# A change to a kernel

A Trainium2 kernel in Tile. Each change is traced through the code before it is run; then its result is given, and at the end why.

## The inputs

From the reference program:

~~~python
D_MODEL = 1024
BATCH = 1
SEQ = 1024
DEPTH = 2
N_A = DEPTH // 2
N_B = DEPTH - N_A
HEAD_DIM = 64
MIX_WIDTH = D_MODEL
MEM_HEADS = 4
MEM_WIDTH = MEM_HEADS * HEAD_DIM
MEM_LEN = 256
CONV_CH = MIX_WIDTH - MEM_WIDTH
CONV_K = 3
NSA_HEADS = CONV_CH // HEAD_DIM
NSA_KV_GROUPS = 2
NSA_HPG = NSA_HEADS // NSA_KV_GROUPS
N_BRANCH = 3
NSA_Q_WIDTH = NSA_HEADS * HEAD_DIM
NSA_GATE_WIDTH = NSA_HEADS * N_BRANCH
CMP_LEN = 32
CMP_STRIDE = 16
CMP_HIDDEN = 256
SEL_BLOCK = 64
SEL_TOPK = 16
N_LOCAL_SEL = 2
WINDOW = 512
Q_BLOCK = 128
REL_BUCKETS = 32
REL_MAX_DIST = 1024
FF_DIM = 4 * D_MODEL
EPS = 1e-6
NEG = -1e30
FORCE_SCORE = 1e4
kernel_name = "yoco_shortconv_nsa_hybrid"
_drawn_inputs = setup_inputs
def setup_inputs(seed: int = 0) -> dict:
    key = jax.random.key(seed)
    ks = jax.random.split(key, 22)
    def nrm(k, shape, scale):
        return jax.random.normal(k, shape, jnp.float32) * scale
    def gain(k, shape):
        return 1.0 + 0.1 * jax.random.normal(k, shape, jnp.float32)
    a_in = 3 * CONV_CH + MEM_WIDTH
    b_in = NSA_Q_WIDTH + NSA_GATE_WIDTH + MEM_WIDTH
    return {
        "x": nrm(ks[0], (BATCH, SEQ, D_MODEL), 1.0),
        "mem": nrm(ks[1], (BATCH, MEM_LEN, D_MODEL), 1.0),
        "mix_norm": gain(ks[2], (DEPTH, D_MODEL)),
        "a_w_in": nrm(ks[3], (N_A, D_MODEL, a_in), D_MODEL ** -0.5),
        "a_conv_w": nrm(ks[4], (N_A, CONV_K, CONV_CH), CONV_K ** -0.5),
        "b_w_in": nrm(ks[5], (N_B, D_MODEL, b_in), D_MODEL ** -0.5),
        "b_q_gain": gain(ks[6], (N_B, HEAD_DIM)),
        "kv_norm": gain(ks[7], (D_MODEL,)),
        "w_kv_shared": nrm(ks[8], (D_MODEL, 6 * NSA_KV_GROUPS * HEAD_DIM), D_MODEL ** -0.5),
        "k_gain": gain(ks[9], (N_BRANCH, HEAD_DIM)),
        "cmp_pos": nrm(ks[10], (2, CMP_LEN, HEAD_DIM), 0.1),
        "cmp_w1": nrm(ks[11], (2, CMP_LEN * HEAD_DIM, CMP_HIDDEN), (CMP_LEN * HEAD_DIM) ** -0.5),
        "cmp_w2": nrm(ks[12], (2, CMP_HIDDEN, HEAD_DIM), CMP_HIDDEN ** -0.5),
        "rel_bias": nrm(ks[13], (REL_BUCKETS, NSA_HEADS), 0.5),
        "mem_norm": gain(ks[14], (D_MODEL,)),
        "mem_w_kv": nrm(ks[15], (DEPTH, D_MODEL, 2 * MEM_WIDTH), D_MODEL ** -0.5),
        "mem_q_gain": gain(ks[16], (DEPTH, HEAD_DIM)),
        "mem_k_gain": gain(ks[17], (DEPTH, HEAD_DIM)),
        "w_out": nrm(ks[18], (DEPTH, MIX_WIDTH, D_MODEL), MIX_WIDTH ** -0.5),
        "mlp_norm": gain(ks[19], (DEPTH, D_MODEL)),
        "w_up": nrm(ks[20], (DEPTH, D_MODEL, FF_DIM), D_MODEL ** -0.5),
        "w_down": nrm(ks[21], (DEPTH, FF_DIM, D_MODEL), FF_DIM ** -0.5),
    }
def setup_inputs(seed=0):
    import zlib
    import numpy as np
    out = dict(_drawn_inputs(seed))
    spreads = {}
    factors = {'b_q_gain': 8.0,
     'kv_norm': 3.485,
     'k_gain': 8.0,
     'cmp_pos': 3.876,
     'mem_norm': 7.456,
     'mem_q_gain': 8.0,
     'mem_k_gain': 8.0}
    for name, (base, spread) in spreads.items():
        noise = np.random.default_rng([zlib.crc32(name.encode()), seed]).standard_normal(out[name].shape)
        drawn = base * np.exp(spread * noise) if base else spread * noise
        out[name] = __import__('jax').numpy.asarray(drawn.astype(out[name].dtype))
    for name, factor in factors.items():
        out[name] = (out[name] * factor).astype(out[name].dtype)
    return out
~~~

## The kernel

This version passes the check below. Parts that the changes do not touch are left out, as marked.

~~~python
import heapq
import math
from contextlib import ExitStack
import concourse.bass as bass
import concourse.tile as tile
from concourse import mybir
from concourse._compat import with_exitstack
F32 = mybir.dt.float32
F32R = mybir.dt.float32r
AF = mybir.ActivationFunctionType
OP = mybir.AluOpType
AX = mybir.AxisListType
S, D = 1024, 1024
ORDER = 'uUKccccMddddqQ', 'uUKccccMddddQq'
P2 = [0, 0, 1, 0, 5, 1, 2, 2, 2, 1, 1, 2, 0, 1]
# ... lines 16 to 21 stand in the diff
SS, SW, PT, MMB, LG, TR, WB, TM, RR, MS = 4, 4, 2, 3, 2, 2, 3, 5, 5, 3
CH = 512
KT = D // 128
HD = 64
EPS = 1e-6
BIG = 2.0 ** 100
N_STRIP, N_WSTRIP, N_CSTRIP = 1024, 128, 120
XA = N_STRIP + 127
XB = N_WSTRIP + 127
NY = 127
XC = 16 * NY
WP = XA + XB
# ... lines 34 to 43 left out
class Issue:
    HOP = 0.2
    def __init__(self):
        self.now = 0.0
        self.held = {e: [] for e in "AVP"}
        self.threads = []
    def pe(self, cost):
        self.now += cost
    def chain(self, *ops, at=None):
        t = self.now if at is None else max(at, self.now)
        t += self.HOP
        for engine, cost in ops:
            held = self.held[engine]
            while held and held[0][1] < self.now:
                held.pop(0)
            i = 0
            while i < len(held) and held[i][0] < t + cost:
                t = max(t, held[i][1])
                i += 1
            t += cost
            held.insert(i, (t - cost, t))
            t += self.HOP
        return t
# ... lines 67 to 70 left out
    def run(self, main):
        last = [main, 0.0, False]
# ... lines 73 to 99 left out
def mmc(n):
    return (n if n >= 256 else 4 * n) / 2400
def vc(n):
    return 0.07 + n / 960
def ac(n):
    return 0.2 + n / 1200
@with_exitstack
def trunk(ctx: ExitStack, tc: tile.TileContext, a, out):
    nc = tc.nc
    consts = ctx.enter_context(tc.tile_pool(name="consts", bufs=1))
    lo = ctx.enter_context(tc.tile_pool(name="lo", bufs=1))
    sb = ctx.enter_context(tc.tile_pool(name="sb", bufs=1))
    psum = ctx.enter_context(tc.tile_pool(name="psum", bufs=1, space=bass.MemoryType.PSUM))
    dram = ctx.enter_context(tc.tile_pool(name="dram", bufs=1, space=bass.MemoryType.DRAM))
    def home(tag):
        return lo if tag in ("ks", "kw", "qs", "ptH", "ptL") else sb
    V, ACT, POOL, PE, DMA, LD = nc.vector, nc.scalar, nc.gpsimd, nc.tensor, nc.sync, nc.gpsimd
# ... lines 117 to 125 left out
    ACT.activation(half, half, AF.Copy, scale=ones)
# ... lines 127 to 138 left out
    def scratch(name, shape, dt=F32):
        return dram.tile(shape, dt, name=name)
# ... lines 141 to 151 left out
    mkd = [[scratch(f"mkd{l}_{t}", [128, 2, 256]) for t in range(2)] for l in range(2)]
# ... lines 153 to 156 left out
    iss = Issue()
    chain, spawn = iss.chain, iss.spawn
    def tmp(name="tmp"):
        return sb.tile([128, CH], F32, name=name, tag="tmp", bufs=TM)
    class Banks:
        def __init__(self, tag, n):
            self.tag, self.n, self.free = tag, n, [0.0] * n
        def get(self):
            yield lambda: bool(self.free)
            yield heapq.heappop(self.free)
            return psum.tile([128, 512], F32, name=self.tag, tag=self.tag, bufs=self.n)
        def put(self, t):
            heapq.heappush(self.free, t)
    class Room:
        def __init__(self, tag, n, shape):
            self.tag, self.n, self.shape = tag, n, shape
        def get(self, shape=None, dt=F32, keep=0):
            yield lambda: self.left > keep
            self.left -= 1
            return self.tile(shape, dt)
        def tile(self, shape=None, dt=F32):
            return sb.tile(shape or self.shape, dt, name=self.tag, tag=self.tag, bufs=self.n)
        def put(self, k=1):
            self.left += k
    def room(tag, n, shape):
        r = Room(tag, n, shape)
        r.left = n
        return r
    raws = room("raw", 2, [128, 2, CH])
    sss, sws = room("ss", SS, [128, 1088]), room("sw", SW, [128, 640])
    evs = room("ev", 2, [128, 256])
    mm, lgb, trb, pvb = Banks("mm", MMB), Banks("lg", LG), Banks("tr", TR), Banks("pv", 1)
    class Flag:
        def __init__(self, t=None):
            self.t = t
        def wait(self):
            yield lambda: self.t is not None
            yield self.t
    def split(src, H, L):
        ACT.activation(H, src, AF.Copy)
        V.tensor_tensor(L, src, f(H), op=OP.subtract)
    def three(ps, wH, wL, xH, xL, start, stop):
        PE.matmul(ps, wH, xH, start=start, stop=False)
# ... lines 200 to 220 stand in the diff
            split_done[n] = (H, L, chain(("A", ac(w)), ("V", vc(w)), at=t))
# ... lines 222 to 229 stand in the diff
    class Tiles(list):
        pass
    def dense(n, hs, evac, is_late=False, nk=KT, ntok=CH):
        ps = yield from mm.get()
        for k in range(nk):
            if k % 4 == 0:
                H, L = yield from w_get(n + k // 4)
            yield lambda: len(hs) > k and hs[k] is not None
            yield hs[k][2]
            three(ps[:, :ntok], H[:, k % 4], L[:, k % 4], hs[k][0], hs[k][1], k == 0, k == nk - 1)
            iss.pe(3 * mmc(ntok))
        r = evac(ps)
        if is_late:
            late(r)
        else:
            mm.put(r if isinstance(r, float) else (yield from r))
    def token_r(sq, rhs, nv, scale, at, npart=128, ntok=CH):
        nt = ntok // 128
        yield at
        ps = yield from trb.get()
# ... lines 250 to 253 left out
        ms = sb.tile([128, 8], F32, name="ms", tag="ms", bufs=MS)
        V.tensor_scalar(ms[:, :nt * nv], ps[:, :nt * nv], scale, EPS, op0=OP.mult, op1=OP.add)
        r = sb.tile([128, 8], F32, name="r", tag="rr", bufs=RR)
        POOL.tensor_tensor(r[:, :nt * nv], ms[:, :nt * nv], half[:, :nt * nv], op=OP.pow)
        t = chain(("V", 0.1))
        trb.put(t)
        return r, chain(("P", 0.4 + 0.17 * nt * nv), at=t)
    def bcast_r(r, at, ntok=CH):
        nt = ntok // 128
        yield at
        ps = yield from trb.get()
# ... lines 265 to 268 left out
    R, Hs = {}, {}
    def x_norm(key, xs, ntok=CH):
        acc = (yield from raws.get())[:, 0]
        for k in range(KT):
            x, t = yield from xs(k)
            yield t
            if k == 0:
                ACT.activation(acc[:, :ntok], x, AF.Square)
                t = chain(("A", ac(ntok)))
            else:
                q = tmp("sq")
# ... lines 280 to 284 left out
    def row_r(key, acc, t, ntok=CH):
        r, t = yield from token_r(acc, ones, 1, 1.0 / D, t, ntok=ntok)
        raws.put()
        ps = yield from bcast_r(r, t, ntok)
        rs = sb.tile([128, CH], F32, name="rs", tag="rs", bufs=2)
# ... lines 290 to 292 left out
        R[key] = (rs, t)
    def p_tile(k):
        return (lo.tile([128, CH], F32R, name="pH", tag="pH", bufs=8),
                lo.tile([128, CH], F32R, name="pL", tag="pL", bufs=8))
    def q_tile(k=0):
        return (lo.tile([128, CH], F32R, name="qH", tag="qH", bufs=8),
                lo.tile([128, CH], F32R, name="qL", tag="qL", bufs=8))
    def s_tiles():
        res = []
        for tag, w, bufs in (("ks", 4, 1), ("kw", 4, 1), ("vs", 2, 1), ("vw", 2, 1), ("T", 2, 2), ("T", 2, 2)):
# ... lines 303 to 313 left out
    def late_norm(key, xs, g0, tiles):
# ... lines 315 to 318 left out
        for k in range(KT):
            x, t = yield from xs(k)
            yield t
            H, L = tiles(k)
# ... lines 323 to 332 left out
    def x_scale(key, xs, rkey, g0, tiles, ntok=CH, pace=0.6):
        hs = Hs[key]
        yield lambda: rkey in R
        rs, t = R.pop(rkey) if rkey[0] != "b" else R[rkey]
        yield t
        for k in range(KT):
            x, t = yield from xs(k)
            yield t
            h = tmp("h")
            V.scalar_tensor_tensor(h[:, :ntok], x, prm[:, g0 + k:g0 + k + 1], rs[:, :ntok],
                                   op0=OP.mult, op1=OP.mult)
            H, L = tiles(k)
            split(h[:, :ntok], H[:, :ntok], L[:, :ntok])
            t = chain(("V", vc(ntok)), ("A", ac(ntok)), ("V", vc(ntok)))
            hs.append((H[:, :ntok], L[:, :ntok], t))
            yield iss.now + pace
        getattr(xs, "close", int)()
    RQ = {}
    def halves(ps, gcol, n):
        H, L = (sb.tile([128, CH], F32R, name=x, tag="tmp", bufs=TM)[:, :n] for x in ("hnH", "hnL"))
        ACT.activation(H, ps, AF.Copy, scale=gcol)
        V.scalar_tensor_tensor(L, ps, gcol, f(H), op0=OP.mult, op1=OP.subtract)
        return H, L
    def gain_only(ps, gcol, dst, key, done, rkey):
        rq = yield from raws.get()
        raw, q = rq[:, 0], rq[:, 1]
        t = iss.now
        if rkey is not None:
            yield lambda: rkey in R
            V.tensor_tensor(raw, ps, R[rkey][0], op=OP.mult)
            ps, t = raw, chain(("V", vc(CH)), at=R[rkey][1])
        ACT.activation(q, ps, AF.Square)
        o = halves(ps, gcol, CH)
        for i in range(2):
            DMA.dma_start(dst[:, i], f(o[i]))
        t0 = chain(("A", ac(CH)), at=t)
        t = chain(("A", ac(CH)), ("V", vc(CH)), at=t)
        def rest():
            r, t1 = yield from token_r(q, ind2, 2, 1.0 / HD, t0)
            raws.put()
            rqt = sb.tile([128, 16], F32, name="rq", tag="rq", bufs=4)
            POOL.tensor_copy(rqt[:, :8], r)
            POOL.tensor_scalar(rqt[:, 8:], r, -1.0, None, op0=OP.mult)
            RQ[key] = rqt
            done.t = max(chain(("P", 0.4), at=t1), t + 2.5)
        spawn(rest())
        return t
    def v_rows(ps, dst):
        vt = sb.tile([128, 4, 128], F32R, name="vt", tag="tmp", bufs=TM)
        src = ps.rearrange("p (h d) -> p h d", d=64)
        ACT.activation(vt[:, :, :64], src, AF.Copy)
        V.tensor_tensor(vt[:, :, 64:], src, f(vt)[:, :, :64], op=OP.subtract)
        DMA.dma_start(dst, f(vt))
        return chain(("A", ac(256)), ("V", vc(256)))
    def bias_setup():
        tab = consts.tile([33, 12], F32, name="tab")
        DMA.dma_start(tab, a["table"])
        tabs = consts.tile([33, 2, 12], F32R, name="tabs")
        split(tab, tabs[:, 0], tabs[:, 1])
        for j in range(NRV // 512):
            oh = lo.tile([33, 512], F32, name="oh", tag="ptH", bufs=PT)
            DMA.dma_start(oh, a["onehot"][:, 512 * j:512 * (j + 1)])
            yield iss.now + 4
            ohr = lo.tile([33, 512], F32R, name="ohr", tag="ptL", bufs=PT)
            ACT.activation(ohr, oh, AF.Copy)
            yield chain(("A", ac(512)))
            ps = yield from lgb.get()
            for i in range(2):
                PE.matmul(ps[:12, :], tabs[:, i], ohr, start=(i == 0), stop=(i == 1))
            iss.pe(0.43)
            rvs = sb.tile([12, 512], F32, name="rvs", tag="tmp", bufs=TM)
            ACT.activation(rvs, ps[:12, :], AF.Copy)
            lgb.put(chain(("A", ac(512))))
            DMA.dma_start(rvd[:, 512 * j:512 * (j + 1)], rvs)
        yield iss.now + 5
        for h in range(12):
            dst = skd[h][0:128 * (WP + 1)].rearrange("(p w) -> p w", w=WP + 1)[:, :WP]
            DMA.dma_start(dst, rvd[h:h + 1, :WP].to_broadcast([128, WP]))
            yield iss.now + 12
        for i in range(8):
            src = rvd[:, WP:WP + XC].rearrange("h (b y) -> b h y", y=NY)
            DMA.dma_start(tcd[16 * i:16 * (i + 1)], src[:, :, 7 - i:7 - i + N_CSTRIP])
            yield iss.now + 12
        z = tmp("z")[:, :128]
        POOL.memset(z, 0.0)
        for c in (31, 63):
            for hl in range(2):
                DMA.dma_start(kcd[:, hl, :, c], z[:64, :2])
            DMA.dma_start(vcd[:, c, :], z[:2, :])
    def mem_norm():
        xs = lo.tile([128, KT, 256], F32, name="memx", tag="ks", bufs=1)
        DMA.dma_start(xs, a["memT"])
        t0 = iss.now + 8
        def src(k):
            yield t0
            return xs[:, k], 0.0
        hH = lo.tile([128, KT, 256], F32R, name="memH", tag="kw", bufs=1)
        hL = [sb.tile([128, 4, 256], F32R, name="memL", tag="T", bufs=2) for _ in range(2)]
        yield from x_norm(("mem",), src, 256)
        yield from x_scale("mem", src, ("mem",), C_MEMG, lambda k: (hH[:, k], hL[k // 4][:, k % 4]), 256)
    FOUR = (mm, mm, lgb, lgb)
    def wide(hs, cols, evac, n, banks):
        kp = 512 // cols
        ps = []
        for b in banks:
            ps.append((yield from b.get())[:, :cols])
        for k in range(KT):
            if k % kp == 0:
                H, L = yield from w_get(n + k // kp, cols)
            yield lambda: len(hs) > k
            yield hs[k][2]
            for j in range(len(ps)):
                xH, xL = (x[:, 128 * j:128 * j + 128] for x in hs[k][:2])
                three(ps[j], xH, xL, H[:, k % kp], L[:, k % kp], k == 0, k == KT - 1)
                iss.pe(3 * mmc(cols))
                yield 0
        spawn(evac(ps, banks))
    def wide_units(m, key, cols, evac, w, banks=FOUR):
        kp = 512 // cols
        hs, ps = Hs[key], []
        def piece(k0, n):
            if k0 == 0:
                for b in banks:
                    ps.append((yield from b.get())[:, :cols])
            H, L = yield from w_get(n, cols)
            for k in range(k0, k0 + kp):
                yield lambda: len(hs) > k
                yield hs[k][2]
                for j in range(len(ps)):
                    xH, xL = (x[:, 128 * j:128 * j + 128] for x in hs[k][:2])
# ... lines 463 to 469 left out
    def heads(ps, banks, nh, gains, dsts, dones, more=None, rkey=None):
# ... lines 471 to 473 left out
        for _ in range(-(-len(ps) // per)):
# ... lines 475 to 480 left out
        rs, rt, ts = [], [], []
# ... lines 482 to 504 left out
        else:
            for i in range(nh // 2):
                rqt = sb.tile([128, 16], F32, name="rq", tag="rq", bufs=4)
                for j in range(0, len(ps), nb):
                    src = rt[j // nb].rearrange("p (j h) -> p j h", h=nh)[:, :, 2 * i:2 * i + 2]
                    for s, v in enumerate((1.0, -1.0)):
                        POOL.tensor_scalar(rqt[:, 8 * s + 2 * j:8 * s + 2 * (j + nb)].rearrange("p (j h) -> p j h", h=2),
                                           src, v, None, op0=OP.mult)
                RQ[rkey + (i,)] = rqt
        yield t
        for i in range(nh // 2):
# ... lines 516 to 520 left out
            t1 = chain(("A", ac(nt)), ("V", vc(nt)))
# ... lines 522 to 527 left out
    def memkv_units(l, flags):
# ... lines 529 to 531 left out
        def evac(ps, banks):
            def more(j):
                t = v_rows(ps[j][:, 256:], mvd[l][128 * j:128 * j + 128])
                dones[2].t = t + 2.5
                return t
            yield from heads(ps, banks, 4, [nmkg[:, l:l + 1]] * 2, mkd[l], dones, more)
        wide_units(m, "mem", 512, evac, a["mkv_w"][l], (mm, lgb))
        return m
    def finish(pv, parts, dst, done):
        ev = yield from evs.get()
        ACT.activation(ev, pv[:, :256], AF.Copy)
        t0 = chain(("A", ac(256)))
        pvb.put(t0)
        mv = sb.tile([128, 256], F32, name="mv", tag="mv", bufs=2)
        w = parts[0][0][1] - parts[0][0][0]
        for (c0, c1), hf in parts:
            lo, ot = 64 * hf, 64 * (1 - hf)
            DMA.dma_start(mv[lo:lo + 64, :w], ev[ot:ot + 64, c0:c1])
        def rest():
            yield t0 + 2.5
            for (c0, c1), hf in parts:
                lo = 64 * hf
# ... lines 554 to 562 left out
    def pt_split(ps, np_, n):
        H = lo.tile([128, 512], F32R, name="ptH", tag="ptH", bufs=PT)
        L = lo.tile([128, 512], F32R, name="ptL", tag="ptL", bufs=PT)
# ... lines 566 to 570 left out
        q = lo.tile([128, 2, CH], F32R, name="qs", tag="qs", bufs=2)
# ... lines 572 to 575 left out
        k = lo.tile([128, 2, 1088], F32R, name="ks", tag="ks", bufs=1)
# ... lines 577 to 580 left out
        v = sb.tile([128, 9, 128], F32R, name="vs", tag="vs", bufs=1)
# ... lines 582 to 585 left out
    def mem_attn(l, c, waits, dones):
# ... lines 587 to 589 left out
        qs = [load_q(mqd[l][c][t]) for t in range(2)]
# ... lines 591 to 595 left out
    def mem_unit(l, c, t, hf, jp, q, kH, kL, v, dones):
# ... lines 597 to 613 left out
        t1 = chain(("V", 0.7), ("A", 1.2))
# ... lines 615 to 619 left out
        before = stage2[0]
# ... lines 621 to 650 left out
        k = lo.tile([128, 2, 1088], F32R, name="ks", tag="ks", bufs=1)
        w = lo.tile([128, 2, 1024], F32R, name="kw", tag="kw", bufs=1)
# ... lines 653 to 658 left out
    def load_v(c, g):
        nck, nt = 32 * (c + 1), CH * (c + 1)
        vs = sb.tile([128, 9, 128], F32R, name="vs", tag="vs", bufs=1)
        vw = sb.tile([128, 8, 128], F32R, name="vw", tag="vw", bufs=1)
# ... lines 663 to 666 left out
    def load_t(c, t):
        q = load_q(qd[c][t])
        ts = []
        for hf in range(2):
            h = 2 * t + hf
            s = sb.tile([128, 1272], F32, name="T", tag="T", bufs=2)
            lo = 512 if c == 0 else 0
# ... lines 674 to 680 left out
    def nsa_first(c, t, il, q, ts, ks, hf, st):
        kH, kL, wH, wL = ks
        i = 4 * c + il
        nck, nk = 32 * (c + 1), 128 * (i + 1)
        w0 = max(0, i - 4)
# ... lines 686 to 690 left out
        T = ts[hf]
# ... lines 692 to 708 left out
        for p0, p1 in pieces(max(nck + nk, 256)):
# ... lines 710 to 716 left out
            t1 = biased(s, lg, d0, d1, p0, T[:, m + d0:m + d1], 1, n)
# ... lines 718 to 721 left out
        for p0, p1 in pieces(max(nw, 256)):
# ... lines 723 to 729 left out
            t1 = biased(w, lg, d0, d1, p0, T[:, m + d0:m + d1], 2, n)
# ... lines 731 to 733 left out
    def nsa_second(c, t, il, ss, sw, st, at, vget, before, done):
        i = 4 * c + il
        nck, nk = 32 * (c + 1), 128 * (i + 1)
        w0 = max(0, i - 4)
# ... lines 738 to 748 left out
        for x, x0, x1, br in ((ss, nck, nck + nk, 1), (sw, 0, nw, 2), (ss, 0, nck, 0)):
# ... lines 750 to 759 left out
        vs, vw, tv = vget()
# ... lines 761 to 766 left out
        for gi, ks in enumerate(groups + [None]):
# ... lines 768 to 782 left out
            if old is not None:
                H, L, t1, ks = old
# ... lines 785 to 796 left out
    def nsa(c, waits, dones):
# ... lines 798 to 800 left out
        for t in range(6):
            g = t // 3
            if t % 3 == 0:
                ks = load_k(c, g)
                vbox = {}
                t1 = iss.now + 8
# ... lines 807 to 812 left out
            for il in range(4):
                st = sb.tile([128, 32], F32, name="st3", tag="st3", bufs=4)
                ss, sw, at = [], [], 0.0
                for hf in range(2):
# ... lines 817 to 819 left out
                    at = max(at, t3)
# ... lines 821 to 823 left out
    X, Qs = {}, {}
# ... lines 825 to 833 left out
    def again(src):
        box = {}
# ... lines 836 to 853 left out
    def reload(src):
        box = {}
# ... lines 856 to 882 left out
    def u_end(c, t, ps):
# ... lines 884 to 887 left out
        free = chain(("V", 0.9))
# ... lines 889 to 899 left out
    def a_u(c, t, n):
        def evac(ps):
            conv_sb["v"] = yield from sws.get()
            t1 = u_end(c, t, ps)
            sws.put()
            return t1
        yield from dense(n, Hs["a", c], evac)
    def a_gate_b(c, t, n):
        def evac(ps):
            yield lambda: ("y", c, t) in conv_sb
            y = conv_sb["y", c, t]
            V.tensor_tensor(y, ps, y, op=OP.mult)
            free = chain(("V", vc(CH)))
            H, L = q_tile()
            split(y, H, L)
            Qs[c][t] = (H, L, chain(("A", ac(CH)), ("V", vc(CH)), at=free))
            sss.put()
            return free
# ... lines 918 to 921 left out
    def first_units(*ns):
        ps = []
        for bank in (mm, mm, mm, lgb):
            ps.append((yield from bank.get()))
        hs = Hs["a", 0]
        for k in range(KT):
            H, L = yield from w_get(ns[k])
# ... lines 929 to 937 left out
        def rest():
            yield lambda: "r2" in conv_sb
            mm.put((yield from gate_c_end(0, ps[2])))
            conv_sb["v"] = yield from sws.get()
            lgb.put(u_end(0, 0, ps[3]))
            sws.put()
        spawn(rest())
    def y_load(l, c, ts, waits):
        for w in waits:
            yield from w.wait()
        for t in ts:
            H, L = q_tile() if l == 0 else p_tile(t)
            LD.dma_start(H, yd[l][c][t][:, 0, :])
            LD.dma_start(L, yd[l][c][t][:, 1, :])
            Qs[c][t] = (H, L, iss.now + 5)
    def out_unit(c, t, load, n):
        def evac(ps):
            yield lambda: len(X[c]) > t
            x = X[c][t][0]
            V.tensor_tensor(x, ps, x, op=OP.add)
            X[c][t][1] = chain(("V", vc(CH)))
            X[c][t][2] += 1
            return X[c][t][1]
        if t == 0:
            spawn(load())
        yield from dense(n, Qs[c], evac)
    As = [None] * KT
    def up_unit(c, l, j, n):
        def evac(ps):
            if l == 0:
                yield lambda: ("m", c) in R
            r = tmp("relu")
            ACT.activation(r, ps, AF.Relu)
            free = chain(("A", ac(CH)))
            if l == 0:
                rs, t = R["m", c]
                V.tensor_tensor(r, r, rs, op=OP.mult)
                ACT.activation(r, r, AF.Square)
                t = chain(("V", vc(CH)), ("A", ac(CH)), at=max(free, t))
            else:
                V.tensor_tensor(r, r, r, op=OP.mult)
                t = chain(("V", vc(CH)), at=free)
            H, L = q_tile()
            split(r, H, L)
            As[j] = (H, L, chain(("A", ac(CH)), ("V", vc(CH)), at=t))
            yield 0
            return free
# ... lines 985 to 990 stand in the diff
            V.tensor_tensor(x, ps, x, op=OP.add)
            X[c][t][1] = chain(("V", vc(CH)))
            X[c][t][2] += 1
            if last is not None:
                DMA.dma_start(last(t), x)
            return X[c][t][1]
        yield from dense(n, As, evac)
    def u_unit(kvi, c, done, n):
        def evac(ps):
            t = tmp("u")
            ACT.activation(t, ps, AF.Copy)
            DMA.dma_start(ud[kvi][:, CH * c:CH * c + CH], t)
            done.t = chain(("A", ac(CH)))
            return done.t
        yield from dense(n, Hs["kv", c], evac)
    def kv_unit(c, dones, n):
        def evac(ps, banks):
            done = dones[2]
            def more(j):
                t = v_rows(ps[j][:, 256:], vd[CH * c + 128 * j:CH * c + 128 * j + 128])
                done.t = t + 2.5
                return t
            yield from heads(ps, banks, 4, [nkg[:, b:b + 1] for b in range(2)],
                             [kd[b][:, :, CH * c:CH * c + CH] for b in range(2)], dones, more)
        yield from wide(Hs["kv", c], 512, evac, n, FOUR)
    def q_unit(c, i, dones, n):
        yield from wide(Hs["b", c], 384, lambda ps, banks: heads(
            ps, banks, 6, [qg] * 3, [qd[c][3 * i + t] for t in range(3)], dones), n, FOUR)
    def memgate_unit(c, dones, n):
        def evac(ps, banks):
            g = consts.tile([128, 4, 36], F32, name=f"gate{c}")
            gf = g.rearrange("p a b -> p (a b)")
            def more(j):
                ACT.activation(g[:, j], ps[j][:, 256:], AF.Exp, scale=-1.0)
                t = chain(("A", ac(36)))
                if j == 3:
                    V.tensor_scalar(gf, gf, 1.0, None, op0=OP.add)
                    V.reciprocal(gf, gf)
                    gates[c] = g
                    dones[2].t = chain(("V", 1.2), at=t)
                return t
            yield from heads(ps, banks, 4, [mqg[:, 1:2]] * 2, [mqd[1][c][t] for t in range(2)], dones,
                             more, (1, c))
        yield from wide(Hs["b", c], 292, evac, n, FOUR)
    FS = {}
    def cmp_start(kvi, c, w):
# ... lines 1037 to 1041 left out
        t0 = 0 if c == 0 else 496
# ... lines 1043 to 1048 left out
        F = yield from sss.get([128, 16, 2, nb])
# ... lines 1050 to 1057 left out
        for i in range(2):
            src = F[:, 8 * i:8 * i + 8].rearrange("p k g c -> p k (g c)")
# ... lines 1060 to 1065 left out
    def cmp_unit(kvi, c, j, flag, n):
# ... lines 1067 to 1072 left out
        ps = hid[kvi, c]
        for k in range(4):
            kk = 4 * j + k
            if k % 2 == 0:
                H, L = yield from w_get(n + k // 2, 256)
# ... lines 1078 to 1085 left out
    def cmp_end(kvi, c, ps, flag):
# ... lines 1087 to 1093 left out
        t1 = chain(("A", ac(256)))
# ... lines 1095 to 1101 left out
        def half_tile(name, tag, bufs):
            return home(tag).tile([128, 2, 64], F32, name=name, tag=tag, bufs=bufs)[:, :, :nr]
# ... lines 1104 to 1107 left out
        V.tensor_tensor(t, y, y, op=OP.mult)
        V.tensor_scalar(t, t, 0.044715, 1.0, op0=OP.mult, op1=OP.add)
        V.tensor_tensor(t, t, y, op=OP.mult)
        ACT.activation(t, t, AF.Tanh, scale=math.sqrt(2.0 / math.pi))
        V.tensor_scalar(t, t, 0.5, 0.5, op0=OP.mult, op1=OP.add)
        hT = half_tile("hT", "mv", 2)
        V.tensor_tensor(hT, t, y, op=OP.mult)
# ... lines 1115 to 1117 left out
        if kvi == 0:
# ... lines 1119 to 1123 left out
            t1 = chain(("A", 0.3))
# ... lines 1125 to 1133 left out
            t1 = chain(("V", 0.1))
# ... lines 1135 to 1143 left out
            o = sb.tile([64, 2, 64], F32R, name="kco", tag="tmp", bufs=TM)
            split(kn[:, :nr], o[:, 0, :nr], o[:, 1, :nr])
            for i in range(2):
                DMA.dma_start(kcd[:, i, :, b0:b0 + nb], f(o)[:, i, :nr].rearrange("p (g c) -> p g c", g=2))
        else:
# ... lines 1149 to 1151 left out
            o = sb.tile([64, 128], F32R, name="vco", tag="tmp", bufs=TM)
            split(po[:nr, :64], o[:nr, :64], o[:nr, 64:])
            lgb.put(chain(("A", 0.3), ("V", 0.2)))
            for g in range(2):
                DMA.dma_start(vcd[g, b0:b0 + nb, :], f(o)[nb * g:nb * g + nb, :])
        flag.t = iss.now + 4
    plan = []
    def unit(lst, fn, *args, w=()):
        lst.append((fn, args, w))
    def start(lst, fn, *args):
        def go():
            gen = fn(*args)
            spawn(gen)
            yield 0
        lst.append((go, (), ()))
# ... lines 1167 to 1176 left out
    def conv_units(m, c, t):
        w = a["a_w"]
        unit(m, a_gate_c, c, t, w=[w[2 + 3 * t]])
        unit(m, a_u, c, t, w=[w[3 + 3 * t]])
        unit(m, a_gate_b, c, t, w=[w[4 + 3 * t]])
    def out_units(c, l, load):
        m = []
        for t in range(KT):
            unit(m, out_unit, c, t, load, w=[a["wo"][l, t]])
        return m
    def x_here():
        yield 0
    def x_load(c, src, ready):
        def load():
            yield ready
            X[c] += [x_tile(src(k)) for k in range(KT)]
# ... lines 1193 to 1201 stand in the diff
        if l == 0:
            yield from late_norm(("m", c), resident(c, 1), C_MLPG, p_tile)
            return
        del Hs["m", c][:]
        R.pop(("m", c), None)
        yield from x_norm(("m", c), resident(c, 1))
        yield from x_scale(("m", c), resident(c, 1), ("m", c), C_MLPG + 8, p_tile)
# ... lines 1209 to 1219 stand in the diff
    normed = set()
    def b_norm(c):
        yield from x_norm(("b", c), resident(c, 5))
        normed.add(c)
    def kv_scale(c):
        yield from x_scale(("kv", c), reload(lambda k: xsd[c][k]), ("b", c), C_KVG, s_tiles())
    def kvb_units(c, flags):
        m = []
        w = a["kv_w"]
        us = [Flag(), Flag()]
        def flag():
# ... lines 1231 to 1234 left out
        for ch in ORDER[c]:
            g = []
            if ch in "uU":
                i = "uU".index(ch)
                unit(g, u_unit, i, c, us[i], w=[w[i]])
                start(g, cmp_start, i, c, us[i])
            elif ch == "K":
                unit(g, kv_unit, c, [flag(), flag(), flag()], w=[(a["kvt_w"], 512)])
            elif ch in "cd":
                i = "cd".index(ch)
                unit(g, cmp_unit, i, c, js[i], fl[i], w=[a["cw1"][i, js[i]]])
                js[i] += 1
            elif ch == "M":
                unit(g, memgate_unit, c, [flag(), flag(), flag()], w=[(a["bm_w"], 292)])
            else:
                i = "Qq".index(ch)
                unit(g, q_unit, c, i, [flag(), flag(), flag()], w=[(a["bq_w"][i], 384)])
# ... lines 1252 to 1258 left out
    def weave(m, groups, gaps):
        res = []
        for n, g in zip(gaps, groups):
            res += m[:n] + g
            del m[:n]
# ... lines 1264 to 1273 left out
    X[0] = []
    def begin():
        for k in range(4):
            X[0].append(x_tile(a["xT"][0, k]))
            if k < WB:
                w_dma(k)
        DMA.dma_start(ident, a["ident"])
        DMA.dma_start(fold, a["fold"])
        DMA.dma_start(ind2, a["ind2"])
    p_free = set()
    def a_norm(c, xs):
        if c == 0:
            yield from late_norm(("a", 0), xs, C_MIXG, p_tile)
            r2 = sb.tile([128, CH], F32, name="r2", tag="vw", bufs=1)
            V.tensor_tensor(r2, R["a", 0][0], R["a", 0][0], op=OP.mult)
            chain(("V", vc(CH)))
# ... lines 1290 to 1295 left out
    def warm():
        z = sb.tile([128, 2, CH], F32, name="zero", tag="T", bufs=2)[:, 0]
        V.memset(z, 0.0)
        ps = yield from trb.get()
        for i in range(NWARM):
            PE.matmul(ps, z[:, :128], z, start=i == 0, stop=i == NWARM - 1)
        trb.put(iss.now)
# ... lines 1303 to 1306 left out
    unit(plan, first_units, w=[a["a_w"][:4, :, 128 * k:128 * k + 128].rearrange("t p c -> p t c") for k in range(KT)])
    unit(plan, a_gate_b, 0, 0, w=[a["a_w"][4]])
# ... lines 1309 to 1314 left out
    for t in range(4, 6):
        conv_units(m, 0, t)
    kv = memkv_units(1, fmk[1])
    plan += mixed(m, kv) + kv[len(m):]
    def after(n, box):
        yield lambda: len(box) >= n
        for x in list(box):
            yield from x.wait()
    def ya(c):
        yield from after(8, fy[c])
        yield from y_load(0, c, [6, 7], [])
    def fresh(lst, c):
        do(lst, lambda: X.__setitem__(c, []))
    start(plan, ya, 0)
    start(plan, m_norm, 0, 0)
    plan += out_units(0, 0, x_here)
# ... lines 1331 to 1342 stand in the diff
    def kv0():
        yield from ya(1)
        yield from kv_scale(0)
    start(plan, kv0)
    for t in range(6):
        conv_units(plan, 1, t)
    fresh(plan, 1)
    start(plan, m_norm, 1, 0)
    m = out_units(1, 0, x_load(1, lambda k: a["xT"][1, k], lambda: 0 in normed))
    s = kvb_units(0, fkv[0])
    m += mlp_units(1, 0)
    plan += weave(m, s, P2)
    start(plan, attention, 0, fkv[0] + fmk[1], fat[0])
    plan += m[:-8]
    def yb(c):
        Qs[c] = [None] * KT
        yield from after(32, fat[c])
        yield from y_load(1, c, list(range(KT)), [])
# ... lines 1361 to 1372 left out
    plan += m[:-8]
    start(plan, yb, 1)
    m = m[-8:]
    plan += m[:NTAIL]
    fresh(plan, 1)
    start(plan, m_norm, 1, 1)
    plan += out_units(1, 1, x_apart)
    plan += m[NTAIL:]
    plan += mlp_units(1, 1)
    items = []
    for fn, args, w in plan:
        ns = []
# ... lines 1385 to 1391 stand in the diff
            yield from fn(*args)
    iss.run(main())
_DEV = ["xT", "memT", "a_w", "am_w", "bq_w", "bm_w", "kv_w", "kvt_w", "mkv_w", "wo", "wu", "wd", "cw1", "cw2",
        "prm", "table", "onehot", "ident", "fold", "ind2"]
def _layout(i):
    import numpy as np
    g = {k: np.asarray(v) for k, v in i.items()}
    def tiles(w):
        k, n = w.shape
        return w.reshape(k // 128, 128, n // 128, 128).transpose(2, 1, 0, 3).reshape(n // 128, 128, -1)
    def rows(w):
        k, n = w.shape
        return w.reshape(-1, 4, 128, n).transpose(0, 2, 1, 3).reshape(-1, 128, 4 * n)
    d = {}
    d["xT"] = g["x"][0].reshape(2, CH, KT, 128).transpose(0, 2, 3, 1)
    d["memT"] = g["mem"][0].reshape(256, KT, 128).transpose(2, 1, 0)
# ... lines 1408 to 1412 left out
    def cols(w):
        return w.reshape(KT, 128, -1).transpose(1, 0, 2).reshape(128, -1)
# ... lines 1415 to 1423 left out
    d["wu"] = np.stack([tiles(g["w_up"][l]) for l in range(2)])
    d["wd"] = np.stack([np.stack([tiles(g["w_down"][l][1024 * b:1024 * b + 1024]) for b in range(4)])
                        for l in range(2)])
    d["cw1"] = np.stack([rows(g["cmp_w1"][j]) for j in range(2)])
    d["cw2"] = g["cmp_w2"].reshape(2, 2, 128, 64).transpose(0, 2, 1, 3)
    p = np.zeros((128, NPRM), np.float32)
    for l in range(2):
        p[:, C_MIXG + 8 * l:C_MIXG + 8 * l + 8] = g["mix_norm"][l].reshape(KT, 128).T
        p[:, C_MLPG + 8 * l:C_MLPG + 8 * l + 8] = g["mlp_norm"][l].reshape(KT, 128).T
        p[:, C_MQG + l] = np.tile(g["mem_q_gain"][l], 2)
        p[:, C_MKG + l] = np.tile(g["mem_k_gain"][l], 2)
    p[:, C_KVG:C_KVG + 8] = g["kv_norm"].reshape(KT, 128).T
    p[:, C_MEMG:C_MEMG + 8] = g["mem_norm"].reshape(KT, 128).T
# ... lines 1437 to 1485 left out
~~~

## The check

Each version is built for the chip and then run in the instruction-level simulator with its race detector on. The run must end, and the outputs must be finite and agree with the reference within bounds. A version can fail by a data race, a semaphore race, a deadlock, NaN or inf, wrong values, a read of memory that it has not written, or a refusal by the build. The simulator fills memory that was never written with NaN and refuses most reads of bytes that still belong to an earlier tile. Tile gives a tile its slot at its first write; tiles of one tag take their slots in the order in which the code first writes them, while other ready work may be reordered; a deadlock over slots is found when the kernel is built. The race detector takes semaphore waits and drains, with what follows from them, as order. Queue order serves between TensorE's matmuls and transposes, except in the row-tile case below; on another engine it does not order a compute instruction's write after an earlier compute instruction's read, whatever the distance. It also counts as data races, when nothing orders them, two engines on one PSUM bank and 32-partition quadrant, reads included; two matmuls from different row tiles of one tiling mode into one bank and quadrant; and two Pool instructions in which different Q7 cores both read or both write the same 16 partitions, the cores being counted from each operand's start partition. A wait on an engine's compute instruction covers its earlier compute instructions. Most reads of SBUF or PSUM bytes last written under another tensor's name are refused, padding included.

## Change 1, to the kernel above

~~~diff
--- before.py
+++ after.py
@@ -16,6 +16,7 @@
 P3 = [8, 0, 0, 0, 0, 1, 1, 0, 1, 0, 1, 1, 0, 4]
 NTAIL = 6
 NWARM = 2
+COMBINED = (0, 0), (1, 1)
 AHEAD = 1
 PACE = 2.5
 LGM = 0.3
@@ -200,21 +201,57 @@
         PE.matmul(ps, wH, xL, start=False, stop=False)
         PE.matmul(ps, wL, xH, start=False, stop=stop)
     units, dma_done, split_done = [], {}, {}
+    class Combo:
+        def __init__(self, box, loads=(), out=None, op=None):
+            self.box, self.loads, self.out, self.op = box, loads, out, op
+    def combos(w0, w1):
+        box = {}
+        return [Combo(box, [("11", w0[:, :512])], "11"),
+                Combo(box, [("21", w1[:, :512]), ("22", w1[:, 512:])], "S1", ("21", "22", OP.add)),
+                Combo(box, [("12", w0[:, 512:])], "12"),
+                Combo(box, (), "S2", ("S1", "11", OP.subtract)),
+                Combo(box, (), "S4", ("12", "S2", OP.subtract)),
+                Combo(box, (), "S3", ("11", "21", OP.subtract)),
+                Combo(box, (), "22")]
     def w_dma(n):
         if n < len(units) and n not in dma_done:
+            u = units[n]
+            if isinstance(u, Combo):
+                for name, src in u.loads:
+                    if name[0] == "1":
+                        t = sb.tile([128, 512], F32, name="wraw", tag="wraw", bufs=WB)
+                    else:
+                        t = sb.tile([128, 512], F32, name="wr2", tag="sw", bufs=SW)
+                    DMA.dma_start(t, src)
+                    u.box[name] = (t, iss.now + 3.5)
+                dma_done[n] = None
+                return
             t = sb.tile([128, 512], F32, name="wraw", tag="wraw", bufs=WB)
-            if len(units[n].shape) == 3:
-                DMA.dma_start(t.rearrange("p (t c) -> p t c", c=128), units[n])
+            if len(u.shape) == 3:
+                DMA.dma_start(t.rearrange("p (t c) -> p t c", c=128), u)
             else:
-                t = t[:, :units[n].shape[1]]
-                DMA.dma_start(t, units[n])
+                t = t[:, :u.shape[1]]
+                DMA.dma_start(t, u)
             dma_done[n] = (t, iss.now + 3.5)
+    combined = set()
+    def w_combine(n):
+        if n < len(units) and isinstance(units[n], Combo) and units[n].op and n not in combined:
+            combined.add(n)
+            u = units[n]
+            w_dma(n)
+            x, y, op = u.op
+            (xt, t0), (yt, t1) = u.box[x], u.box[y]
+            o = sb.tile([128, 512], F32, name="wS", tag="T", bufs=2)
+            POOL.tensor_tensor(o, xt, yt, op=op)
+            u.box[u.out] = (o, chain(("P", 1.45), at=max(t0, t1)))
     def w_split(n):
         if n < len(units) and n not in split_done:
             w_dma(n)
+            w_combine(n)
             H = lo.tile([128, 512], F32R, name="wH", tag="wH", bufs=WB)
             L = lo.tile([128, 512], F32R, name="wL", tag="wL", bufs=WB)
-            raw, t = dma_done[n]
+            u = units[n]
+            raw, t = u.box[u.out] if isinstance(u, Combo) else dma_done[n]
             w = raw.shape[1]
             H, L = H[:, :w], L[:, :w]
             split(raw, H, L)
@@ -222,8 +259,13 @@
     def w_get(n, cols=128):
         for i in range(n, n + WB):
             w_split(i)
+        w_combine(n + WB)
         w_dma(n + WB)
         w_dma(n + WB + 1)
+        for i, far in ((n + WB + 2, 3), (n + WB + 3, 2)):
+            if i < len(units) and isinstance(units[i], Combo) and (far == 3 or not units[i].loads
+                                                                    or units[i].loads[0][0][0] == "2"):
+                w_dma(i)
         H, L, t = split_done[n]
         yield t
         return [x.rearrange("p (k c) -> p k c", c=cols) for x in (H, L)]
@@ -985,6 +1027,136 @@
         if j == 0:
             As[:] = [None] * KT
         yield from dense(n, Hs["m", c], evac, True)
+    HT = CH // 2
+    hold, Ts, t_room = {}, [None] * 4, {}
+    def up_combined(c, l, j, n):
+        k = j % 4
+        def evac(ps):
+            if l == 0:
+                yield lambda: ("m", c) in R
+            if j < 4:
+                yield lambda: not hold
+                r = hold[k] = sb.tile([128, CH], F32, name="ra", tag="vw", bufs=1)
+            else:
+                yield lambda: k in hold
+                tt = yield from sss.get([128, 3 * HT])
+                r = tmp("relu")
+            ACT.activation(r, ps, AF.Relu)
+            free = chain(("A", ac(CH)))
+            if l == 0:
+                rs, t = R["m", c]
+                V.tensor_tensor(r, r, rs, op=OP.mult)
+                ACT.activation(r, r, AF.Square)
+                t = chain(("V", vc(CH)), ("A", ac(CH)), at=max(free, t))
+            else:
+                V.tensor_tensor(r, r, r, op=OP.mult)
+                t = chain(("V", vc(CH)), at=free)
+            if j < 4:
+                V.tensor_tensor(r[:, HT:], r[:, HT:], r[:, :HT], op=OP.subtract)
+                t = chain(("V", vc(HT)), at=t)
+            H, L = q_tile()
+            split(r, H, L)
+            As[j] = (H, L, chain(("A", ac(CH)), ("V", vc(CH)), at=t))
+            if j >= 4:
+                ra = hold[k]
+                V.tensor_tensor(tt[:, :HT], r[:, HT:], ra[:, HT:], op=OP.subtract)
+                V.tensor_tensor(tt[:, HT:CH], tt[:, :HT], ra[:, :HT], op=OP.subtract)
+                V.tensor_tensor(tt[:, CH:], tt[:, :HT], r[:, :HT], op=OP.subtract)
+                t23 = t_room[c, l][k // 2]
+                t4 = t_room[c, l][2 + k // 2][:, k % 2]
+                H, L = t23[:, 2 * (k % 2)], t23[:, 2 * (k % 2) + 1]
+                split(tt[:, :CH], H, L)
+                split(tt[:, CH:], t4[:, :HT], t4[:, HT:])
+                sss.put()
+                del hold[k]
+                Ts[k] = (H, L, t4, chain(("V", 3 * vc(HT)), ("A", ac(CH)), ("V", vc(CH)), ("A", ac(HT)),
+                                         ("V", vc(HT)), at=t))
+            yield 0
+            return free
+        if j == 0:
+            As[:] = [None] * KT
+            Ts[:] = [None] * 4
+            if (c, l) not in t_room:
+                t_room[c, l] = [lo.tile([128, 4, CH], F32R, name="t23", tag=x, bufs=1) for x in ("ks", "kw")]
+                t_room[c, l] += [lo.tile([128, 2, CH], F32R, name="t4", tag="qs", bufs=2) for _ in range(2)]
+        yield from dense(n, Hs["m", c], evac, True)
+    sums = {}
+    def sums_get(c, l, t):
+        if t < 4:
+            tag = "ptL" if t else "ptH"
+            r = [lo.tile([128, 2, HT], F32, name="sums", tag=tag, bufs=PT) for _ in range(2)]
+            return [r[0][:, 0], r[0][:, 1], r[1][:, 0], r[1][:, 1]]
+        if t == 4 and l == 0:
+            r = sb.tile([128, 4, HT], F32, name="sums", tag="vs", bufs=1)
+        else:
+            r = (yield from raws.get()).rearrange("p a b -> p (a b)").rearrange("p (a b) -> p a b", b=HT)
+        return [r[:, i] for i in range(4)]
+    def down_pair(c, l, t, b, last, *ns):
+        A, B = slice(0, HT), slice(HT, CH)
+        yield lambda: len(X[c]) > t + 1
+        x0, x1 = X[c][t][0], X[c][t + 1][0]
+        if b == 0:
+            sums[t] = yield from sums_get(c, l, t)
+        s1, s5, s6, s7 = sums[t]
+        def operand(i, k):
+            if i < 2:
+                H, L, at = As[k]
+            elif i in (2, 4):
+                H, L, at = As[k + 4]
+            else:
+                H, L, t4, at = Ts[k]
+                if i == 6:
+                    return t4[:, A], t4[:, B], at
+            h = (A, B, A, A, B, B)[i]
+            return H[:, h], L[:, h], at
+        def add(to, x, y=None, op=OP.add):
+            V.tensor_tensor(to, to if y is None else y, x, op=op)
+        into = s1, s5, x0[:, A], s6, x0[:, B], s7, x1[:, A]
+        for i in range(7):
+            H, L = yield from w_get(ns[i])
+            bank = yield from mm.get()
+            ps = bank[:, :HT]
+            for k in range(4):
+                yield lambda: (As[k] if i < 2 else As[k + 4] if i in (2, 4) else Ts[k]) is not None
+                xH, xL, at = operand(i, k)
+                yield at
+                three(ps, H[:, k], L[:, k], xH, xL, k == 0, k == 3)
+                iss.pe(3 * mmc(HT))
+            if b == 0 and i in (0, 1, 3, 5):
+                ACT.activation(into[i], ps, AF.Copy)
+                free = chain(("A", ac(HT)))
+            else:
+                add(into[i], ps, op=OP.subtract if i == 6 else OP.add)
+                free = chain(("V", vc(HT)))
+            mm.put(free)
+            n = 0
+            if b == 3:
+                if i == 0:
+                    add(x0[:, A], s1)
+                    n = 1
+                elif i == 1:
+                    add(x0[:, B], s5)
+                    add(x1[:, B], s5)
+                    n = 2
+                elif i == 3:
+                    add(s6, s1)
+                    add(x0[:, B], s6)
+                    n = 2
+                elif i == 5:
+                    add(s7, s6)
+                    add(x1[:, A], s7)
+                    add(x1[:, B], s7)
+                    n = 3
+                    if t == 6 or (t == 4 and l):
+                        raws.put()
+            if n:
+                free = chain(("V", n * vc(HT)), at=free)
+            if i in (4, 6):
+                j = t + (i == 6)
+                X[c][j][1] = free
+                X[c][j][2] += 1
+                if last is not None:
+                    DMA.dma_start(last(j), X[c][j][0])
     def down_unit(c, t, last, n):
         def evac(ps):
             x = X[c][t][0]
@@ -1193,9 +1365,12 @@
         return load
     def x_apart():
         yield lambda: Qs[1][KT - 1] is not None
-        for tag in ("ks", "kw"):
-            x = home(tag).tile([128, 4, CH], F32, name="x2", tag=tag, bufs=1)
-            for j in range(4):
+        for i in range(4):
+            if i < 3:
+                x = yield from sss.get([128, 2, CH])
+            else:
+                x = sb.tile([128, 2, CH], F32, name="x2", tag="vs", bufs=1)
+            for j in range(2):
                 DMA.dma_start(x[:, j], xsd[1][len(X[1])])
                 X[1].append([x[:, j], iss.now + 4, 0])
     def m_norm(c, l):
@@ -1209,11 +1384,17 @@
     def mlp_units(c, l):
         m = []
         for b in range(4):
-            for j in range(8):
-                unit(m, up_unit, c, l, j, w=[a["wu"][l, 8 * b + j]])
             last = None
             if b == 3:
                 last = (lambda t: xsd[c][t]) if l == 0 else (lambda t: out[c, t])
+            if (c, l) in COMBINED:
+                for j in (0, 4, 1, 5, 2, 6, 3, 7):
+                    unit(m, up_combined, c, l, j, w=[a["wu"][l, 8 * b + j]])
+                for t in range(0, 8, 2):
+                    unit(m, down_pair, c, l, t, b, last, w=combos(a["wd"][l, b, t], a["wd"][l, b, t + 1]))
+                continue
+            for j in range(8):
+                unit(m, up_unit, c, l, j, w=[a["wu"][l, 8 * b + j]])
             for t in range(8):
                 unit(m, down_unit, c, t, last, w=[a["wd"][l, b, t]])
         return m
@@ -1331,12 +1512,12 @@
     m = mlp_units(0, 0)
     plan += m[:8]
     start(plan, bias_setup)
-    plan += m[8:-16]
+    plan += m[8:-12]
     start(plan, a_norm, 1, again(lambda k: a["xT"][1, k]))
-    plan += m[-16:-8]
+    plan += m[-12:-4]
     do(plan, lambda: p_free.add(1))
     start(plan, b_norm, 0)
-    plan += m[-8:]
+    plan += m[-4:]
     unit(plan, qmem_wide, fmq[1], w=[(a["am_w"], 512)])
     start(plan, mem_attn, 0, 1, fmq[1] + fmk[0], fy[1])
     fkv, fat = {0: [], 1: []}, {0: [], 1: []}
@@ -1385,7 +1566,7 @@
         for x in w:
             ns.append(len(units))
             x, step = x if isinstance(x, tuple) else (x, 512)
-            units += [x] if len(x.shape) == 3 else [x[:, i:i + step] for i in range(0, x.shape[1], step)]
+            units += [x] if isinstance(x, Combo) or len(x.shape) == 3 else [x[:, i:i + step] for i in range(0, x.shape[1], step)]
         items.append((fn, args + tuple(ns)))
     def main():
         for fn, args in items:
~~~

### Trace

1. The diff in order:
   - `COMBINED = (0, 0), (1, 1)`: these (chunk, layer) MLPs take a new path.
   - `Combo`, `combos`, `w_dma`, `w_combine`, `w_split`, `w_get`: seven weight units per output pair. Raw blocks go in tags "wraw" (3 slots) and "sw" (4), sums in "T" (2).
   - `up_combined`: "vw", `sss`, "tmp", with results kept in "ks", "kw" and both "qs" slots.
   - `sums_get`: "ptH", "ptL", "vs", `raws`.
   - `down_pair`: seven 256-column products per pair through `mm`, added into x.
   - `x_apart`: x moves to three "ss" tiles and one "vs".
   - `mlp_units`: 8 ups and 4 pairs per block, 48 items. The plan slices become -12 and -4.
   - `units +=` accepts a `Combo`.

2. Is the algebra right? With A the weights and B the activations, for j<4 `r[:, HT:]` becomes B12-B11 = T1, so As[k] = (B11, T1). For j>=4, tt holds B22-T1 = T2, then T2-B11 = B22-B12 = T3, then T2-B21 = T4. The weights are S1 = 21+22, S2 = S1-11, S4 = 12-S2 and S3 = 11-21. The products in order are 11·B11, S1·T1, 12·B21, S2·T2, S4·B22, S3·T3 and 22·T4. At b==3, x0[A] gets P1 and P2. x0[B] gets P3, P5 and s6+s1. s7+s6 goes to both halves of x1, x1[B] also gets P5, and x1[A] loses P4. That is Winograd's form, and it is correct.

3. Are x and its count complete when announced? The last write of x0 is i=4 and of x1 is i=6, which is where `X[c][j][2] += 1` and the output DMA sit. Four blocks plus the out unit give 5, as `resident(c, 5)` expects.

4. Do the weight buffers recycle? Per pair, "wraw" takes 11 (unit 0) and 12 (unit 2). The next pair's 12 is unit 9, loaded at w_get(4). By then the first 11 has had its last read in code, S3's combine at w_get(2). "sw" has four slots for two pairs of 21/22. "T": S1, S2, then S4 over S1 after S2's combine and S1's split, then S3 over S2 after S4's combine. At w_get(n), w_combine(n+3) follows the splits of n to n+2, so each reader comes earlier. No cycle.

5. Are the operands legal? Every VectorE add has at most one PSUM input (`ps`). The Pool combine reads and writes SBUF only. Each product fills 256 columns of its own bank, with start at k==0. t23 is 2048 elements, against 2176 for ks and 2048 for kw. The tt tile of 768 fits "ss". Legal.

6. How long do the sums live? `if b == 0: sums[t] = yield from sums_get(...)`, and the last reads are under `if b == 3`. At t=0, "ptH" gives `for _ in range(2)` tiles, and PT = 2, so both slots. At t=2, "ptL" gives both its slots. They are held from block 0's pairs to block 3's pairs.

7. Does anything else write ptH or ptL within that span? The plan reads `plan += m[:8]`, `start(plan, bias_setup)`, `plan += m[8:-12]`. m[:8] is block 0's eight ups, and m[8] is the pair t=0 of block 0. So bias_setup starts just before the first sums are taken. It allocates per trip `oh ... tag="ptH", bufs=PT` and `ohr ... tag="ptL", bufs=PT`. The definition of NRV is left out, but the printed reads take `rvd[..., WP:WP + XC]`. WP = 1151+255 = 1406 and XC = 16·127 = 2032, together 3438 columns, which the loop over `NRV // 512` must write, so at least 7 trips.

8. Could all seven trips be emitted before the sums? Each trip holds `yield iss.now + 4` and then a chain of about 0.6 plus hops, so about 5 µs, or 35 for seven. A product in down_pair costs 4·3·256/2400 = 1.28 µs. The first sums tile is written at i=0 and the second at i=3, some 5 µs in, while bias_setup is on trip 0 or 1. Main would have to stand still for some 30 µs to let bias_setup finish. It waits for weights (3.5 after their DMA), for `mm` banks and for As and Ts of ups just emitted, and a pair takes about 9 µs of matmul time. So several of the trips come in code after both ptH sums tiles.

9. Trace of ptH: oh0 takes a slot and is released by its ACT copy. The sums tile r[0] takes one and is kept. oh1 may fall before or after r[1], which takes the other slot. From then on oh2 and later (up to oh6) find both slots held. Their release needs block 3's pair t=0: `add(s6, s1)` and, at i=5, `add(s7, s6)` and the x1 adds. ptL behaves alike once the pair t=2 has written its sums, which blocks ohr as well.

10. Is this only a delay, with other work reordered past it? Wraw DMAs of other tags may go on. But bias_setup after each trip allocates `rvs ... tag="tmp", bufs=TM`, written by ACT from the matmul on ohr. Tiles of tag tmp are first written in code order. Blocks 1 to 3 of the same MLP allocate `r = tmp("relu")` for j>=4, later in code than those rvs tiles, since the trips end within some 35 µs while block 0's pairs alone take 36 and block 1 follows. So the relu of a later block waits for rvs.

11. The cycle: oh of a middle trip waits for the release of a ptH sums tile; that release waits for block 3's down_pair; its operands As and Ts come from block 3's `relu` tiles; those tmp tiles wait in tag order for rvs; rvs waits for the matmul on ohr; ohr waits for oh. No member has another way out. The Python generators do not notice it, because ptH/ptL have no Room counting them: bias_setup calls `lo.tile` directly, and sums_get does so too.

12. Remaining places, briefly. raws: in (0,0) only t=6 holds one of two, leaving one for a_norm. In (1,1) both are held by t=4 and t=6. The m_norm there needs its raw before the ups, and row_r puts it back. x_apart keeps three of four sss entries, leaving one for tt, which is put back each time. In (1,1) the ptH/ptL users include the attentions, whose outputs yb has already waited for before the out units.

13. Weighing: arithmetic, operand legality and weight recycling hold. The slot cycle from steps 7 to 11 follows from the plan order and tag sizes, and slots are judged at build, before any value or race is simulated. The forecast is a deadlock over the ptH/ptL slots between bias_setup and the sums of the first combined MLP.

Verdict before the run: it deadlocks (chance of passing: 6 in 100).

### Result

The version deadlocked.

~~~text
DeadlockException: Deadlock detected!
Tile x_7760 (needed by I-7761, InstDMACopy from kernel.py::869) is waiting for a slot of tag 'x' (without tag= or offset=, a tile's tag is its name) of pool 'sb' (bufs=8); all of that tag's slots are held by x_186, x_190, x_194, x_198, x_255, x_282, x_302, x_329.
Tile ks_6666 (needed by I-6667, InstDMACopy from kernel.py::621) is waiting for a slot of tag 'ks' (without tag= or offset=, a tile's tag is its name) of pool 'lo' (bufs=1); all of that tag's slots are held by t23_2190.
Tile oh_2722 (needed by I-2723, InstDMACopy from kernel.py::436) is waiting for a slot of tag 'ptH' of pool 'lo' (bufs=2); all of that tag's slots are held by sums_2622, sums_2623.
Tile wraw_3039 (needed by I-3040, InstDMACopy from kernel.py::225) is waiting for a slot of tag 'wraw' (without tag= or offset=, a tile's tag is its name) of pool 'sb' (bufs=3); all of that tag's slots are held by wraw_2834, wraw_2876, wraw_2987.
Tile wS_2965 (needed by I-2966, InstTensorTensor from kernel.py::245) is waiting for a slot of tag 'T' of pool 'sb' (bufs=2); all of that tag's slots are held by wS_2898, wS_2945.
Tile mm_2878 (needed by I-2879, InstMatmult from kernel.py::200) is waiting for a slot of tag 'mm' (without tag= or offset=, a tile's tag is its name) of pool 'psum' (bufs=3); all of that tag's slots are held by mm_2784, mm_2806, mm_2858.
Tile wH_2894 (needed by I-2896, InstActivation from kernel.py::197) is waiting for a slot of tag 'wH' (without tag= or offset=, a tile's tag is its name) of pool 'lo' (bufs=3); all of that tag's slots are held by wH_2828, wH_2854, wH_2872.
Tile wr2_3535 (needed by I-3536, InstDMACopy from kernel.py::225) is waiting for a slot of tag 'sw' of pool 'sb' (bufs=4); all of that tag's slots are held by wr2_2836, wr2_2838, wr2_2989, wr2_2991.
If the tiles on a line above must be live at the same time, raise bufs= for their tag or give some of them another tag.
  line 1662, in kernel: with _tile.TileContext(nc) as tc:
~~~

## Trying a fix

Steps 7, 9 and 11 found it. The `oh_2722` line names tag 'ptH', full with `sums_2622` and `sums_2623`. The repair moves `oh` and `ohr` to "tmp", whose five slots hold no sums and already carry `rvs`; this clears "ptL" too.

~~~diff
--- before.py
+++ after.py
@@ -433,8 +433,8 @@
         split(tab, tabs[:, 0], tabs[:, 1])
         for j in range(NRV // 512):
-            oh = lo.tile([33, 512], F32, name="oh", tag="ptH", bufs=PT)
+            oh = sb.tile([33, 512], F32, name="oh", tag="tmp", bufs=TM)
             DMA.dma_start(oh, a["onehot"][:, 512 * j:512 * (j + 1)])
             yield iss.now + 4
-            ohr = lo.tile([33, 512], F32R, name="ohr", tag="ptL", bufs=PT)
+            ohr = sb.tile([33, 512], F32R, name="ohr", tag="tmp", bufs=TM)
             ACT.activation(ohr, oh, AF.Copy)
             yield chain(("A", ac(512)))
~~~

The bias trips no longer need a slot that the sums keep, so `rvs` and the later relu tiles can proceed. Both tiles are 2048 bytes per partition, the size of a tmp slot, so no space is added. Each trip keeps one or two of five slots briefly and takes, besides them, an `lgb` bank. The remaining risk is a second fault in the long-held "ks", "kw", "vs" or raw tiles, or in the Winograd sums, which were never simulated. Chance of passing: 66 in 100.

The patched version passed the check.

The run confirms that with `oh` and `ohr` in "tmp" nothing blocks and the values agree; the patched version was not run on a chip. The patch cures the fault and keeps the whole change, giving up only room in "tmp". "Steps 7, 9 and 11 found it" goes too far: step 11's "those tmp tiles wait in tag order for rvs" names a later link than the one that stopped the build.

## Why change 1 failed

One tag's tiles are first written in code order, and a tile gets its slot only at that write. This closes the cycle before tmp matters, likely in block 0's pair t=2. Its `sums` are in "ptL" and come in code after an `ohr` that is written from the waiting `oh`. So products 0, 1 and 3 cannot be copied out, while product 2 goes into x0. Three mm banks stay full and the next product finds none, so block 3, which frees "ptH", is never reached.

Before the change no `sums` held these tags. The users printed there, the trips of `bias_setup` and `pt_split`, need no later MLP block to release their tiles. In "tmp" the trips are again in line with work that does not wait for block 3.

On a chip. The build stops while the instructions are being ordered, so no program exists and nothing reaches a chip.

On a chip. The build stops while the instructions are being ordered, so no program exists and nothing reaches a chip.

The trace in hindsight. Steps 6 to 9 decided it: `sums` kept to block 3 against the `oh` of later trips, as the message prints. Step 9's "once the pair t=2 has written its sums" is likely false: those tiles sit behind a stalled `ohr`. Hence steps 10 and 11 name a later link than the one that stopped the build; the three held mm banks fit pair t=2 of block 0. The 1.28, 9 and 36 µs and the 3438 columns recount correctly. Step 7 bounded the left-out NRV from the printed reads. Step 4's weight slots appear in the message only as victims. The pass of the patched version bears out steps 2 to 5 and 12 in the simulator: values agree, and no second slot cycle or race showed.

To carry over. When a change lets long-lived tiles take every slot of a tag that a concurrently emitted setup loop also uses, check that their release waits for nothing that stands behind one of the loop's later tiles, by data or by code order in another tag the two share. If it does, let all of the loop's tiles come in code before the long-lived ones, leave the loop a free slot, or give its tiles a tag whose slots are released without that wait.
